# A change to a kernel

A Trainium2 kernel in raw Bass. Each change is traced through the code before it is run; then its result is given, and at the end why.

## The inputs

From the reference program:

~~~python
D_MODEL = 1024
BATCH = 1
SEQ = 512
DEPTH = 2
DEC_BATCH = 1
DEC_SEQ = 32
PAST_LEN = 1024
CHUNK = 64
Q_BLOCK = 128
MLA_HEADS = 8
MLA_D_NOPE = 64
MLA_D_ROPE = 32
MLA_D_V = 64
MLA_Q_RANK = 256
MLA_KV_RANK = 256
MLA_SCALE = (MLA_D_NOPE + MLA_D_ROPE) ** -0.5
ROPE_THETA = 10000.0
MASK_VALUE = -1e30
HG_HEADS = 4
HG_DK = 128
HG_DV = 128
LB_TINY = 1e-30
CM_CHUNK = 128
CM_GROUPS = 4
CM_WIDTH = 512
CM_GROUP_DIM = CM_WIDTH // CM_GROUPS
D_FF = -(-8 * D_MODEL // (3 * 256)) * 256
ALPHA = (2 * DEPTH) ** 0.25
BETA = (8 * DEPTH) ** -0.25
EPS = 1e-5
SPLIT_SIZES = (MLA_Q_RANK, MLA_KV_RANK, MLA_D_ROPE,
               HG_HEADS * HG_DK, HG_HEADS * HG_DK, HG_HEADS * HG_DV, HG_HEADS * HG_DV,
               CM_WIDTH, CM_WIDTH, D_MODEL, D_MODEL, D_MODEL)
D_IN = sum(SPLIT_SIZES)
kernel_name = "hybrid_mla_hgrn2_chunkmlp_stream_step"
~~~

The reference program's inputs, by name, type and shape:

~~~text
x_prompt: float32 [1, 512, 1024]
x_sample: float32 [1, 32, 1024]
cache_mla_ckv: float32 [2, 1, 1024, 256]
cache_mla_krope: float32 [2, 1, 1024, 32]
state_hgrn: float32 [2, 1, 4, 128, 128]
emb_ln_g: float32 [1024]
emb_ln_b: float32 [1024]
w_in: float32 [2, 1024, 6688]
q_norm_g: float32 [2, 256]
w_uq: float32 [2, 256, 768]
w_uk: float32 [2, 256, 8, 64]
kv_norm_g: float32 [2, 256]
w_uv: float32 [2, 256, 8, 64]
hg_lb: float32 [2, 512]
hg_norm_g: float32 [2, 4, 128]
cm_ln_g: float32 [2, 512]
cm_ln_b: float32 [2, 512]
cm_ws: float32 [2, 4, 128, 128]
cm_bs: float32 [2, 4, 128]
w_pa: float32 [2, 512, 1024]
w_pb: float32 [2, 512, 1024]
w_pc: float32 [2, 512, 1024]
w_o: float32 [2, 1024, 1024]
ln1_g: float32 [2, 1024]
ln1_b: float32 [2, 1024]
w_up: float32 [2, 1024, 5632]
w_down: float32 [2, 2816, 1024]
ln2_g: float32 [2, 1024]
ln2_b: float32 [2, 1024]
~~~

## The kernel

This version passes the check below. Parts that the changes do not touch are left out, as marked.

~~~python
from contextlib import ExitStack
import itertools
import numpy as np
import concourse.bass as bass
from concourse import mybir
F32 = mybir.dt.float32
F32R = mybir.dt.float32r
BF16 = mybir.dt.bfloat16
U8 = mybir.dt.uint8
ALU = mybir.AluOpType
ACT = mybir.ActivationFunctionType
AX = mybir.AxisListType
P = 128
DEPTH, D = 2, 1024
NP, NS = 512, 32
T = NP + NS
HALF = T // 2
PAST = 1024
KD = D // P
QR, KVR, ROPE, NOPE, HEADS, DV = 256, 256, 32, 64, 8, 64
QD = NOPE + ROPE
SCALE = QD ** -0.5
MASKED = -1e30
HH, CW, FF = 4, 512, 2816
KF = FF // P
# ... lines 26 to 28 left out
POOL_LO = (1, 3, 5)
LEVELS = [1, 2, 4, 8, 16, 32, 64]
C_CKV, C_KR, C_HQ = QR, QR + KVR, QR + KVR + ROPE
C_HF, C_HI, C_HG, C_CU, C_CV, C_GATE = (C_HQ + 512 * i for i in range(1, 7))
# ... lines 33 to 35 left out
U_UV, U_MB, U_MA, U_WO, U_UP, U_DN, UNITS = 46, 48, 68, 84, 92, 136, 160
# ... lines 37 to 51 left out
def merge_b_order(engine):
# ... lines 53 to 70 left out
    for r in range(4):
        rows_at = {}
# ... lines 73 to 80 left out
            tensor(rows_at[i], "rows", e)
# ... lines 82 to 175 left out
def host_constants():
    i = np.arange(P)
    ident = np.eye(P, dtype=np.float32)
    upper = (i[:, None] <= i[None, :]).astype(np.float32)
    rows = np.zeros((2, 4, T), np.float32)
# ... lines 181 to 198 left out
def program(nc, A, OUT, ctx):
    def sb(name, shape, dt=F32):
        return ctx.enter_context(nc.sbuf_tensor(name, shape, dt))
    xgh, xgl = sb("xh", [P, KD, T + 2], F32R), sb("xl", [P, KD, T + 2], F32R)
# ... lines 203 to 206 left out
    cst = sb("cst", [P, 2 * P + T + 1])
    levelmask = sb("levelmask", [P, len(LEVELS), P], U8)
    ones = sb("ones", [P, 3, P])
    vecs, vcol = sb("vecs", [64, P]), sb("vcol", [P, 64])
    pvec, pcol, lbcol, lbl = sb("pvec", [32, P]), sb("pcol", [P, 32]), sb("lbcol", [P, 4, DEPTH, HH]), sb("lbl", [P, 2, HH])
    tmp, gs = sb("tmp", [P, T]), sb("gs", [P, 2, T])
    small = sb("small", [P, 160])
    ident, upper = cst[:, 0:P], cst[:, P:2 * P]
    rot, late = cst[:, 2 * P:2 * P + T], cst[:, 2 * P + T:2 * P + T + 1]
    ones_d, ones_kv, ones_v = ones[:, 0, :], ones[:, 1, :], ones[:, 2, :]
    V_QG, V_KVG, V_HGG, V_L1G, V_L1B, V_L2G, V_L2B, NV = 0, 2, 4, 8, 16, 24, 32, 40
    V_AG, V_AB = NV, NV + KD
# ... lines 219 to 225 left out
    TOKENS = (0, P, 2 * P, 3 * P, T - P)
# ... lines 227 to 234 left out
    sq = at_off("sq", 115328, [P, 4, T])
    hh, hl = at_off("hh", 17408, [P, KF, T], F32R), at_off("hl", 65280, [P, KF, T], F32R)
    ysum = at_off("ysum", 113152, [P, T])
# ... lines 238 to 248 left out
    S = at_off("S", 101376, [P, 2, HH, P])
# ... lines 250 to 273 left out
    yout = at_off("yout", 17408, [P, 5, D])
    maskin = at_off("maskin", 40000, [P, len(LEVELS), P])
    acc = [ctx.enter_context(nc.psum_tensor(f"acc{i}", [P, 1024], F32)) for i in range(2)]
    ring = ctx.enter_context(nc.psum_tensor("ring", [P, 2048], F32))
    bank = [ring[:, 512 * i:512 * i + 512] for i in range(4)]
    PER = {
# ... lines 280 to 316 left out
    def S_(name):
        if name not in sem:
            sem[name] = ctx.enter_context(nc.semaphore(name))
        return sem[name]
# ... lines 321 to 329 left out
        return S_(name), (16 if name in DMA_SEMS else 1)
    def at(name, layer, k):
        assert k + BEFORE.get(name, 0) > 0 or isinstance(layer, int) and layer > 0, name
        return S_(name), layer * PER[name] + (k + BEFORE.get(name, 0))
    def x_split(layer, k):
        which, k = k // KD, k % KD
# ... lines 336 to 339 left out
    tile_at, group_at = {}, {}
    TILES = 152
    PER["tile_free0"], PER["tile_free1"] = (TILES + 1) // 2, TILES // 2
    GROUPS = PER["group_ready"]
# ... lines 344 to 371 left out
    def tile_freed(name, layer, i=0, per=0):
        t = tile_at[name]
        return at(f"tile_free{t % 2}", layer, t // 2 + 1 + (per // 2) * i)
    def tile_free(name, times=1):
        return inc(f"tile_free{tile_at[name] % 2}", times)
    def group_ready(name, layer):
        return at("group_ready", layer, group_at[name] + 1)
    def group_freed(name, layer):
        g = group_at[name]
        return at(f"group_free{g % 4}", layer, g // 4 + 1)
    def group_free(name):
# ... lines 383 to 394 stand in the diff
        eng.sem_inc(S_(f"{name}_passed"), 1)
    def later_halves(ap, v):
        return ap.rearrange("p (b s m) -> p b s m", s=2, m=LEVELS[v - 1])[:, :, 1, :]
    w_in = A["w_in"].rearrange("l (k p) c -> l p k c", p=P)
    w_gate = A["w_in"][:, :, C_GATE:C_GATE + 3 * D].rearrange("l (k p) (g o c) -> l g o p k c", p=P, g=3, c=P)
    w_pa, w_pb, w_pc, w_o = (A[n].rearrange("l (k p) (o c) -> l o p k c", p=P, c=P) for n in ("w_pa", "w_pb", "w_pc", "w_o"))
    w_up = A["w_up"].rearrange("l (k p) (g f c) -> l g f p k c", p=P, g=2, c=P)
    w_dn = A["w_down"].rearrange("l (k p) (o c) -> l o p k c", p=P, c=P)
    w_uq = A["w_uq"].rearrange("l (k p) (r c) -> l r p k c", p=P, c=2 * QD)
    w_uk = A["w_uk"].rearrange("l (k p) (r h) n -> l r p k (h n)", p=P, h=2)
    w_uv = A["w_uv"].rearrange("l (k p) h v -> l k p (h v)", p=P)
    def raw3(n, k, c, start=0):
        return raw[n % RAW][:, start:start + k * c].rearrange("p (k c) -> p k c", c=c)
# ... lines 408 to 410 left out
    def _(sp):
        def load(l, n, dst, src, i=0, per=0, first=True):
            if first:
                sp.wait_ge(*at("w_lo", l, max(n - RAW + 1, 0) + per * i))
                passed(sp, "sp")
            sp.dma_start(dst, src).then_inc(S_(f"load{n % RAW}"), 16)
        for c in (0, 2):
            sp.dma_start(xin[:, c, :], x_tiles[c]).then_inc(S_(f"xin{c}_load"), 16)
        sp.dma_start(xin[96:128, 4, :], A["x_sample"].rearrange("b t d -> (b t) d")).then_inc(S_("xin4_load"), 16)
        sp.wait_ge(S_("xin3_load"), 16)
        sp.dma_start(raw3(0, 2, 512), w_in[0, :, 0:2, C_CV:C_CV + 512]).then_inc(S_("load0"), 16)
        sp.dma_start(raw3(1, 2, 512), w_in[0, :, 2:4, C_CV:C_CV + 512]).then_inc(S_("load1"), 16)
        for l in layers():
# ... lines 424 to 453 left out
            for n in range(U_MA, U_WO):
                c, part = unit_ma(n)
                if part == 0:
                    load(l, n, raw3(n, KD, P), w_gate[l, 0, c])
                else:
                    load(l, n, raw3(n, 4, P), w_pa[l, c])
            with sp.Fori(0, 2) as i:
                for j in range(4):
                    load(l, U_WO + j, raw3(U_WO + j, KD, P), w_o[l, 4 * i + j], i, 4)
            with sp.Fori(0, KF // 2) as i:
                for j in range(4):
                    load(l, U_UP + j, raw3(U_UP + j, KD, P), w_up[l, j % 2, 2 * i + j // 2], i, 4)
            for c in range(8):
# ... lines 467 to 486 stand in the diff
        ntile = [0]
        def group(name, layer, pro=False):
            g = ngroup[0]
            ngroup[0] += 1
            group_at[name] = g
            if not (pro and g < 4):
                if pro:
                    pe.wait_ge(S_(f"group_free{g % 4}"), g // 4)
                else:
                    pe.wait_ge(*at(f"group_free{g % 4}", layer, g // 4))
            return bank[g % 4]
        def tile(name, layer, i=0, per=0):
            t = ntile[0]
            ntile[0] += 1
            tile_at[name] = t
            pe.wait_ge(*at(f"tile_free{t % 2}", layer, t // 2 + (per // 2) * i))
            return acc[t % 2]
        def unit_ready(layer, n, i=0, per=0):
# ... lines 505 to 512 left out
        def wide(dst, n, ks, hi, lo, k0=0, start=True, stop=True, kw=P, off=0, col=0, ready=None):
# ... lines 514 to 525 left out
        def token_major(layer, first, name):
            dsts = None
            for n in range(4):
# ... lines 529 to 532 left out
                for c in range(5):
                    t0 = c * P if c < 4 else T - P
# ... lines 535 to 562 left out
        ngroup[0] = 0
# ... lines 564 to 587 left out
        def tree_level(layer, v):
# ... lines 589 to 593 left out
            for c in range(5 if v <= 5 else 4):
                g = group(f"tree{v}_{c}", layer)
                w, t0, q0 = (P, c * P, c * P) if c < 4 else (NS, T - P, NP)
# ... lines 597 to 615 left out
        def keys_to_rows(layer, c):
# ... lines 617 to 619 left out
            t0 = c * P if c < 4 else T - P
# ... lines 621 to 650 left out
        def hgrn_sums(layer, c):
            g = group(f"hn{c}", layer)
            pe.wait_ge(*at("h_sq", layer, c + 1))
            t0 = TOKENS[c]
# ... lines 655 to 682 left out
        def latents_to_rows(layer):
            pe.wait_ge(*at("lat_done", layer, 1))
            for c in range(5):
                t0 = c * P if c < 4 else T - P
# ... lines 687 to 693 left out
            for c in range(5):
                t0 = c * P if c < 4 else T - P
# ... lines 696 to 766 left out
        def sample_scores(layer, e):
# ... lines 768 to 772 left out
            for c in range(3):
                g = group(f"ss{e}{c}", layer)
                n = 512 if c < 2 else NS
                ks = slice(512 * c, 512 * c + n)
# ... lines 777 to 810 left out
        def first_norm_squares(layer):
            group("sums0", layer)
            squares = group("squares0", layer)
# ... lines 814 to 816 left out
        def first_norm_sums(layer):
            sums = gbank("sums0")
# ... lines 819 to 822 left out
        def first_norm_last_squares(layer):
            squares = gbank("squares0")
            pe.wait_ge(*at("ln_sq", layer, KD))
# ... lines 826 to 828 left out
        def first_norm_mean(layer, b):
            g = group(f"mean0{b}", layer)
            pe.matmul(g[:, 0:HALF], ones_d, ysum[:, b * HALF:(b + 1) * HALF], start=True, stop=True).then_inc(*inc("group_ready"))
        def first_norm_rstd(layer):
# ... lines 833 to 837 left out
            spread(rest, 0, 79, NS).then_inc(*inc("group_ready"))
        def layer_norm(layer, which):
            sums, squares = group(f"sums{which}", layer), group(f"squares{which}", layer)
            pe.wait_ge(*at("sq_sum", layer, 6 * (which + 1)))
            for c, t0 in enumerate(TOKENS):
                pe.matmul(squares[:, c:c + 1], sq[:, 0, t0:t0 + P], ones_d[:, 0:1], start=c == 0, stop=False, skip_group_check=True)
            pe.wait_ge(*at("res_s", layer, 8 * (which + 1)))
            for c, t0 in enumerate(TOKENS):
                last = pe.matmul(sums[:, c:c + 1], ysum[:, t0:t0 + P], ones_d[:, 0:1], start=c == 0, stop=True, skip_group_check=True)
            last.then_inc(*inc("group_ready"))
            pe.wait_ge(*at("ln_sq", layer, KD * (which + 1)))
            for c, t0 in enumerate(TOKENS):
                last = pe.matmul(squares[:, c:c + 1], sq[:, 3, t0:t0 + P], ones_d[:, 0:1], start=False, stop=True, skip_group_check=True)
            last.then_inc(*inc("group_ready"))
            dst = tile("mean1", layer)
            for b in range(2):
                last = pe.matmul(dst[:, b * 512:b * 512 + HALF], ones_d, ysum[:, b * HALF:(b + 1) * HALF], start=True, stop=True)
            last.then_inc(*inc("ln_stat"))
# ... lines 856 to 861 stand in the diff
            ngroup[0] = ntile[0] = 0
            token_major(l, U_CV, "cv")
            for k in range(4):
                proj(l, U_CU + k, f"cu{k}")
                if k == 0:
                    vector_columns(l)
                if k == 1:
# ... lines 869 to 1016 left out
            t0 = ntile[0]
# ... lines 1018 to 1039 left out
            with pe.Fori(1, KF // 2) as i:
                for j in range(4):
# ... lines 1042 to 1045 left out
                    last.then_inc(*inc("w_used", KF // 2 - 1))
            ntile[0] = t0 + 2 * KF
            for c in range(8):
                for j, (k0, kn) in enumerate(DOWN):
                    n = U_DN + 3 * c + j
                    unit_ready(l, n)
                    if j == 0:
                        dst = tile(f"dn{c}", l)
                    if c == 0:
                        pe.wait_ge(*at("h_lo", l, k0 + kn))
# ... lines 1056 to 1088 stand in the diff
            return act.activation(dst, src, ACT.Copy)
        def loaded(l, n, i=0, per=0):
            act.wait_ge(S_(f"load{n % RAW}"), l * PER[f"load{n % RAW}"] + (LOAD_AT[n] + 4 * per * i))
        def slot_free(l, n, i=0, per=0):
            act.wait_ge(*at("w_used", l, max(n - 1, 0) + per * i))
        def hi_part(l, n, i=0, per=0, times=1, width=SLOT):
            loaded(l, n, i, per)
# ... lines 1096 to 1139 left out
        def gate(l, name, n, k):
# ... lines 1141 to 1143 left out
            act.activation(two(gs[:, k % 2, :]), tile_view(tile_at[f"g{name}{k}"]), ACT.Sigmoid).then_inc(*tile_free(f"g{name}{k}"))
        def early_mean(l, which):
            for b in range(2):
                act.wait_ge(*group_ready(f"early{which}{b}", l))
                copy((gs[:, 0, :] if which else tmp[:, :])[:, b * HALF:(b + 1) * HALF], gbank(f"early{which}{b}")[:, 0:HALF]).then_inc(*group_free(f"early{which}{b}"))
        def square(l, which, k):
            act.wait_ge(*at("ln_centered", l, 7 * which + k + 1))
            if k > 2:
                act.wait_ge(*at("sq_sum", l, 6 * which + k - 2))
            act.activation(sq[:, 1 + (k - 1) % 2 if k else 0, :], y[:, k, :], ACT.Square).then_inc(*inc("ln_sq"))
        def gained_hi(k):
            act.activation(xh[:, k, :], y[:, k, :], ACT.Identity, scale=vcol[:, V_L1G + k:V_L1G + k + 1]).then_inc(*inc("xu_hi"))
        def gain_columns(l):
            copy(xgh[:, :, 0], vcol[:, V_L1G:V_L1G + KD])
            copy(xgh[:, :, 1], vcol[:, V_L1B:V_L1B + KD]).then_inc(*inc("xu_col_hi"))
        def residual_of(l, k):
            act.wait_ge(*at("x_norm", l, k + 1))
            act.activation(y[:, k, :], y[:, k, :], ACT.Identity, bias=vcol[:, V_AB + k:V_AB + k + 1],
                           scale=vcol[:, V_AG + k:V_AG + k + 1]).then_inc(*inc("x_res"))
        def last_square(l, name):
            act.activation(small[:, 80:81], eps, ACT.Sqrt)
            act.wait_ge(*tile_freed(name, l))
            act.activation(sq[:, 3, :], y[:, 7, :], ACT.Square).then_inc(*inc("ln_sq"))
        def norm_std(l, which):
            act.wait_ge(*at("ln_var", l, which + 1))
            act.activation(small[:, 70:75], small[:, 86:91], ACT.Sqrt, bias=eps).then_inc(*inc("ln_std"))
        def first_norm(l):
            last_square(l, "wo7")
            gained_hi(7)
            hi_part(l, U_UP + 1)
            norm_std(l, 0)
            act.wait_ge(*group_ready("rest0", l))
            copy(two(rs[:, :]), wide_group("rstd0")).then_inc(*inc("ln_r"))
# ... lines 1177 to 1182 stand in the diff
            next_hi(l, UNITS + 1)
            act.wait_ge(*at("ln_exact", l, 1))
            copy(two(tmp[:, :]), mean_view(1)).then_inc(*tile_free("mean1"))
            for k in range(KD):
                act.wait_ge(*at("ln_scaled", l, k + 1))
                act.activation(y[:, k, :], y[:, k, :], ACT.Identity, bias=vcol[:, V_L2B + k:V_L2B + k + 1]).then_inc(*inc("ln_biased"))
                act.wait_ge(*at("ln_biased", l, k + 1))
                copy(xh[:, k, :], y[:, k, :]).then_inc(*inc("x_hi"))
        eps = small[:, 95:96]
        def scaled_lo(k):
            act.activation(y[:, k, :], xl[:, k, :].bitcast(F32), ACT.Copy, scale=ALPHA).then_inc(*inc("res_a"))
        def x_to_features(c):
            w, t0, s0 = (P, c * P, 0) if c < 4 else (NS, NP, 96)
            for h in range(2):
                b_ = (2 + 2 * c + h) % 4
                act.wait_ge(S_("pro_group"), 3 + 2 * c + h)
                src = bank[b_][:, :].rearrange("p (k t) -> p k t", k=4)[:, :, s0:s0 + w]
                copy(y[:, 4 * h:4 * h + 4, t0:t0 + w], src).then_inc(S_(f"group_free{b_}"), 1)
        act.dma_start(xin[:, 1, :], x_tiles[1]).then_inc(S_("xin1_load"), 16)
        act.dma_start(pvec[0:8, :], A["emb_ln_g"].rearrange("(k p) -> k p", p=P)).then_inc(S_("xv_load"), 16)
        act.dma_start(pvec[8:16, :], A["emb_ln_b"].rearrange("(k p) -> k p", p=P)).then_inc(S_("xv_load"), 16)
        act.dma_start(pvec[16:24, :], A["hg_lb"].rearrange("l (h p) -> (l h) p", p=P)).then_inc(S_("xv_load"), 16)
        act.dma_start(cst[:, 0:P], A["consts"][:, 0:P]).then_inc(S_("const_load"), 16)
        act.dma_start(xin[:, 3, :], x_tiles[3]).then_inc(S_("xin3_load"), 16)
        act.wait_ge(S_("set_a"), 2)
        for c in range(5):
# ... lines 1209 to 1212 left out
            act.activation(small[:, 40 + c:41 + c], small[:, 11 + 2 * c:12 + 2 * c], ACT.Sqrt, bias=eps).then_inc(S_("emb_std"), 1)
# ... lines 1214 to 1223 left out
        for l in layers():
# ... lines 1225 to 1238 left out
            act.activation(small[:, 40:45], small[:, 10:20].rearrange("p (c s) -> p c s", s=2)[:, :, 1], ACT.Sqrt,
                           bias=eps).then_inc(*inc("cv_std"))
# ... lines 1241 to 1270 left out
            def keys_rows(c):
                act.wait_ge(*group_ready(f"kt{c}", l))
                dst, src = Kt[:, c % 2, :], gbank(f"kt{c}")[:, :]
# ... lines 1274 to 1298 left out
            def hgrn_std(c):
                act.wait_ge(*group_ready(f"hn{c}", l))
                act.activation(small[:, H_STD + HH * c:H_STD + HH * c + HH], gbank(f"hn{c}")[:, 0:HH], ACT.Sqrt,
                               bias=eps).then_inc(*group_free(f"hn{c}"))
# ... lines 1303 to 1356 left out
            def exps(e):
# ... lines 1358 to 1361 left out
                act.activation(prob(e, nk), gbank(f"s{e}")[:, 0:nk], ACT.Exp, bias=small[:, 36 + e % 4:37 + e % 4],
                               scale=SCALE, accum_out=small[:, 32 + e % 4:33 + e % 4]).then_inc(*group_free(f"s{e}"))
# ... lines 1364 to 1367 left out
            for step, *arg in merge_b_order("ACT"):
# ... lines 1369 to 1399 left out
                elif step == "ql_out":
                    pair, = arg
                    act.wait_ge(*group_ready(f"ql{pair}", l))
                    for j in range(2):
                        src = gbank(f"ql{pair}")[:, 0:4 * NS].rearrange("p (k j s) -> p k j s", k=2, j=2)[:, :, j, :]
# ... lines 1405 to 1441 left out
            def sample_heads(e):
                act.wait_ge(*group_ready(f"sa{e}", l))
                src = gbank(f"sa{e}")[0:DV, 0:P].rearrange("p (r j s) -> p r j s", j=2, s=NS)
# ... lines 1445 to 1504 left out
            def up_out(j, f, i, times):
                if j % 2 == 0:
                    act.wait_ge(*at("up_lin", l, 2 * f + 1))
                    act.wait_ge(*at("h_lo", l, f))
                    act.activation(gs[:, 1, :], gs[:, 0, :], ACT.Sigmoid, bias=small[:, UP_COL + 1:UP_COL + 2]).then_inc(*inc("up_sig", times))
                else:
                    act.wait_ge(*at("up_h", l, f + 1))
                    copy(hh[:, f, :], gs[:, 1, :]).then_inc(*inc("h_hi", times))
            for j in range(4):
                hi_part(l, U_UP + j + 2)
                up_out(j, j // 2, 0, 1)
            with act.Fori(1, KF // 2) as i:
                for j in range(4):
                    hi_part(l, U_UP + j + 2, i, 4, KF // 2 - 1)
# ... lines 1519 to 1526 stand in the diff
                    for k in ((0, 1) if c == 0 else (c + 1,) if c < 7 else ()):
# ... lines 1528 to 1537 stand in the diff
            return dve.tensor_tensor(out, a, b, op)
        def f32(ap):
            return ap.bitcast(F32)
        def lo_part(l, n, i=0, per=0, times=1, width=SLOT):
            dve.wait_ge(*at("w_hi", l, n + 1 + per * i))
            tt(wlo[n % 2][:, 0:width], raw[n % RAW][:, 0:width], f32(whi[n % 2][:, 0:width]), ALU.subtract).then_inc(*inc("w_lo", times))
        def negated_lo(out, src, hi):
            dve.scalar_tensor_tensor(out, src, -1.0, hi, ALU.mult, ALU.subtract)
        def next_lo(l, n):
            if n in (U_KR, U_KR + 1):
                dve.wait_ge(*at("w_hi", l, n + 1))
                r = raw3(n, 4, ROPE)
# ... lines 1550 to 1552 left out
                tt(w[:, :, 112:128], r[:, :, 0:16], f32(h[:, :, 112:128]), ALU.subtract).then_inc(*inc("w_lo"))
# ... lines 1554 to 1598 left out
                tt(two(ysum[:, :]), two(ysum[:, :]), tile_view(tile_at[name]), ALU.add).then_inc(*inc("res_s"))
# ... lines 1600 to 1609 left out
        def early_center(l, which, k):
# ... lines 1611 to 1615 left out
            tt(y[:, k, :], y[:, k, :], gs[:, 0, :] if which else tmp[:, :], ALU.subtract).then_inc(*inc("ln_centered" if k < 7 else "ln_ahead"))
# ... lines 1617 to 1619 left out
        def norm_sums(l, which):
            dve.wait_ge(*group_ready(f"sums{which}", l))
            dve.tensor_copy(small[:, 81:86], gbank(f"sums{which}")[:, 0:5]).then_inc(*group_free(f"sums{which}"))
            dve.wait_ge(*group_freed(f"sums{which}", l))
            tt(small[:, 81:86], small[:, 81:86], small[:, 81:86], ALU.mult).then_inc(*inc("ln_square"))
        def norm_var(l, which):
            dve.wait_ge(*group_ready(f"squares{which}", l))
            dve.wait_ge(*at("ln_square", l, which + 1))
            tt(small[:, 86:91], gbank(f"squares{which}")[:, 0:5], small[:, 81:86], ALU.subtract).then_inc(*group_free(f"squares{which}"))
            dve.wait_ge(*group_freed(f"squares{which}", l))
            dve.sem_inc(*inc("ln_var"))
        def norm_rstd(l, which):
            dve.wait_ge(*at("ln_std", l, which + 1))
            dve.reciprocal(small[:, 75:80], small[:, 70:75]).then_inc(*inc("ln_rstd"))
        def first_norm(l):
            norm_sums(l, 0)
            gained_lo(l, 7)
            lo_part(l, U_UP + 1)
            norm_var(l, 0)
            norm_rstd(l, 0)
            dve.wait_ge(*group_ready("mean01", l))
            dve.wait_ge(*at("ln_r", l, 1))
            dve.scalar_tensor_tensor(two(tmp[:, :]), mean_view(0), -1.0, two(rs[:, :]), ALU.mult, ALU.mult).then_inc(*inc("ln_m"))
# ... lines 1643 to 1648 stand in the diff
                    dve.wait_ge(*tile_freed("mean1", l))
                tt(two(y[:, k, :]), two(y[:, k, :]), two(tmp[:, :]) if k else mean_view(1), ALU.subtract).then_inc(*inc("ln_exact"))
            norm_sums(l, 1)
            norm_var(l, 1)
            norm_rstd(l, 1)
            dve.wait_ge(*at("ln_stat", l, 1))
            center(0)
            dve.wait_ge(*at("ln_stat", l, 2))
            rstd = flat_view(tile_at["rstd1"])
            for k in range(KD):
                dve.wait_ge(*at("ln_exact", l, k + 1))
                dve.scalar_tensor_tensor(two(y[:, k, :]), two(y[:, k, :]), vcol[:, V_L2G + k:V_L2G + k + 1], rstd,
                                         ALU.mult, ALU.mult).then_inc(*inc("ln_scaled"))
                if k < KD - 1:
                    center(k + 1)
                if k == 7:
                    dve.wait_ge(*at("ln_scaled", l, KD))
                    dve.sem_inc(*tile_free("rstd1"))
                for j in ((k - 1,) if k < 7 else (6, 7)):
                    if j >= 0 and j not in POOL_LO:
                        dve.wait_ge(*at("x_hi", l, j + 1))
                        tt(xl[:, j, :], y[:, j, :], f32(xh[:, j, :]), ALU.subtract).then_inc(*inc("x_lo_dve"))
                if k == 2:
                    next_lo(l, UNITS + 1)
# ... lines 1673 to 1735 left out
        for l in layers():
# ... lines 1737 to 1759 left out
            def mixed(c):
                dve.wait_ge(*group_ready(f"mix{c}", l))
                w, t0 = (P, c * P) if c < 4 else (NS, NP)
# ... lines 1763 to 1878 left out
            def state_after(c):
# ... lines 1880 to 1884 left out
                if c < 4:
                    dve.wait_ge(*group_freed(f"st{c - 1}", l))
                    src, dst, f0 = S[:, (c - 1) % 2], S[:, c % 2], c * P
                else:
                    dve.wait_ge(*at("s_load", l, 16))
                    src, dst, f0 = S[:, 0], S[:, 0], NP
# ... lines 1891 to 1983 left out
            def rows(e):
# ... lines 1985 to 2054 left out
            for step, *arg in merge_a_order("DVE"):
# ... lines 2056 to 2064 left out
                elif step == "ya_lo":
                    cols = slice(NP, T) if arg[0] else slice(0, NP)
# ... lines 2067 to 2094 left out
            def up_normalised(j, f, i, times):
# ... lines 2096 to 2102 left out
                dve.wait_ge(*tile_freed(f"up{j}", l, i, 4))
                dve.scalar_tensor_tensor(dst, tmp[:, :], small[:, col:col + 1], dst, ALU.mult, ALU.add).then_inc(*inc("up_lin", times))
# ... lines 2105 to 2108 left out
            def up_out(j, f, i, times):
# ... lines 2110 to 2113 left out
                else:
                    dve.wait_ge(*at("h_hi", l, f + 1))
                    tt(hl[:, f, :], gs[:, 1, :], f32(hh[:, f, :]), ALU.subtract).then_inc(*inc("h_lo", times))
# ... lines 2117 to 2120 left out
            with dve.Fori(1, KF // 2) as i:
                for j in range(4):
                    up_normalised(j, 2 * i + j // 2, i, KF // 2 - 1)
                    lo_part(l, U_UP + j + 2, i, 4, KF // 2 - 1)
                    up_out(j, 2 * i + j // 2, i, KF // 2 - 1)
            for c in range(8):
                ahead = (0, 1) if c == 0 else (c + 1,) if c < 7 else ()
                for j in range(3):
                    if j == 0:
                        for k in ahead:
                            times_rstd(k)
# ... lines 2132 to 2148 stand in the diff
        pool.wait_ge(S_("load0"), 16)
        pool.dma_start(cst[:, P:], A["consts"][:, P:]).then_inc(S_("mask_load"), 16)
        pool.dma_start(maskin[:, :, :], A["masks"]).then_inc(S_("mask_load"), 16)
        def f32(ap):
            return ap.bitcast(F32)
        def layer_norm(l, which):
            for k in range(1, 7):
                pool.wait_ge(*at("ln_sq", l, KD * which + k + 1))
                passed(pool, "pool")
                if k > 1:
# ... lines 2159 to 2165 stand in the diff
        for l in layers():
            rows_ = ((V_QG, "q_norm_g", 2), (V_KVG, "kv_norm_g", 2), (V_L1G, "ln1_g", 8), (V_L1B, "ln1_b", 8),
                     (V_L2G, "ln2_g", 8), (V_L2B, "ln2_b", 8))
            for r, name, k in rows_:
                pool.dma_start(vecs[r:r + k, :], A[name].rearrange("l (k p) -> l k p", p=P)[l]).then_inc(S_("vec_load"), 16)
            pool.dma_start(vecs[V_HGG:V_HGG + HH, :], A["hg_norm_g"][l]).then_inc(S_("vec_load"), 16)
            pool.dma_start(wsr[:, :, :], A["cm_ws"].rearrange("l g i j -> l i g j")[l]).then_inc(S_("cm_load"), 16)
            pool.dma_start(cmg[:, :], A["cm_ln_g"].rearrange("(l o) c -> l o c", o=1)[l].broadcast_to([P, CW])).then_inc(S_("cm_load"), 16)
            pool.dma_start(cmb[:, :], A["cm_ln_b"].rearrange("(l o) c -> l o c", o=1)[l].broadcast_to([P, CW])).then_inc(S_("cm_load"), 16)
            pool.dma_start(cbs[:, :], A["cm_bs"].rearrange("(l o) g i -> l o (g i)", o=1)[l].broadcast_to([P, CW])).then_inc(S_("cm_load"), 16)
            pool.wait_ge(*at("cv_done", l, 5))
            passed(pool, "pool")
            pool.dma_start(OUT["v_s"][l, 0], vcm[96:128, 4, :]).then_inc(S_("v_out"), 16)
            pool.wait_ge(*group_freed("st3", l))
            passed(pool, "pool")
            pool.dma_start(OUT["st_p"][l, 0].rearrange("h k v -> k h v"), S[:, 1, :, :]).then_inc(S_("s_out"), 16)
            pool.wait_ge(*group_ready("st3", l))
            passed(pool, "pool")
            pool.dma_start(S[:, 0, :, :], A["state_hgrn"].rearrange("l b h k v -> l (b k) h v")[l]).then_inc(S_("s_load"), 16)
            pool.wait_ge(*group_freed("st4", l))
            passed(pool, "pool")
            pool.dma_start(OUT["st_s"][l, 0].rearrange("h k v -> k h v"), S[:, 0, :, :]).then_inc(S_("s_out"), 16)
# ... lines 2188 to 2190 left out
            for j in range(2):
                pool.dma_start(qp[96:100, j, :], A["mask_rows"][0]).then_inc(S_("mask_rows"), 16)
                pool.dma_start(kp[96:100, j, :], A["mask_rows"][1]).then_inc(S_("mask_rows"), 16)
            pool.wait_ge(*at("s_out", l, 32))
            pool.wait_ge(*at("yb_lo", l, HH))
            passed(pool, "pool")
            pool.dma_start(ctm[:, 0:8, :], A["cache_mla_ckv"].rearrange("l b (c p) r -> l p (b c) r", p=P)[l]).then_inc(S_("c_load"), 16)
            pool.dma_start(krc[:, :, :], A["cache_mla_krope"].rearrange("l b (c p) r -> l p (b c) r", p=P)[l]).then_inc(S_("c_load"), 16)
            pool.wait_ge(*group_freed("krtm", l))
            passed(pool, "pool")
            pool.dma_start(OUT["ckv_p"][l, 0].rearrange("(c p) r -> p c r", p=P), ktm[:, :, :]).then_inc(S_("ktm_out"), 16)
            pool.dma_start(OUT["ckv_s"][l, 0], ctm[96:128, 8, :]).then_inc(S_("ktm_out"), 16)
# ... lines 2203 to 2208 stand in the diff
        pool.wait_ge(*at("s_out", DEPTH, 0))
    wrong = {n: (k, PER.get(n)) for n, k in used.items() if PER.get(n) != k * (16 if n in DMA_SEMS else 1)}
    assert not wrong, wrong
_INS = ["x_prompt", "x_sample", "cache_mla_ckv", "cache_mla_krope", "state_hgrn", "emb_ln_g", "emb_ln_b",
        "w_in", "q_norm_g", "w_uq", "w_uk", "kv_norm_g", "w_uv", "hg_lb", "hg_norm_g", "cm_ln_g", "cm_ln_b",
        "cm_ws", "cm_bs", "w_pa", "w_pb", "w_pc", "w_o", "ln1_g", "ln1_b", "w_up", "w_down", "ln2_g", "ln2_b"]
_OUTS = {"y_p": (1, NP, D), "y_s": (1, NS, D), "ckv_p": (DEPTH, 1, NP, KVR), "kr_p": (DEPTH, 1, NP, ROPE),
         "st_p": (DEPTH, 1, HH, P, P), "ckv_s": (DEPTH, 1, NS, KVR), "kr_s": (DEPTH, 1, NS, ROPE),
         "st_s": (DEPTH, 1, HH, P, P), "v_s": (DEPTH, 1, NS, CW)}
# ... lines 2218 to 2234 left out
~~~

## The check

Each version is built for the chip and then run in the instruction-level simulator with its race detector on. The run must end, and the outputs must be finite and agree with the reference within bounds. A version can fail by a data race, a semaphore race, a deadlock, NaN or inf, wrong values, a read of memory that it has not written, or a refusal by the build. The simulator fills memory that was never written with NaN and refuses most reads of bytes that still belong to an earlier tile. The race detector takes semaphore waits and drains, with what follows from them, as order. Queue order serves between TensorE's matmuls and transposes, except in the row-tile case below; on another engine it does not order a compute instruction's write after an earlier compute instruction's read, whatever the distance. It also counts as data races, when nothing orders them, two engines on one PSUM bank and 32-partition quadrant, reads included; two matmuls from different row tiles of one tiling mode into one bank and quadrant; and two Pool instructions in which different Q7 cores both read or both write the same 16 partitions, the cores being counted from each operand's start partition. A wait on an engine's compute instruction covers its earlier compute instructions. Most reads of SBUF or PSUM bytes last written under another tensor's name are refused, padding included.

## Change 1, to the kernel above

~~~diff
--- before.py
+++ after.py
@@ -383,12 +383,30 @@
         return inc(f"group_free{group_at[name] % 4}")
     def gbank(name):
         return bank[group_at[name] % 4]
-    def rows_at(c, h):
-        if c == 4:
-            return acc[tile_at["yT4"] % 2][:, 512 * h:512 * h + 512]
-        if h == 0:
-            return bank[c][:, :]
-        return acc[tile_at["yT01"] % 2][:, 512 * c:512 * c + 512] if c < 2 else bank[c - 2][:, :]
+    LAST = DEPTH - 1
+    ROWS = ((0, 0), (1, 0), (2, 0), (3, 0), (0, 1), (1, 1), (2, 1), (3, 1), (4, 0), (4, 1))
+    SPREAD = 66
+    gain_rows = (cst[0:SPREAD, 2 * P:2 * P + 512], gs[0:SPREAD, 1, 0:512])
+    gain_split = xgh[:, 0:2, :].rearrange("p k t -> p (k t)")[:, 0:D]
+    token_stats = xgl[:, 2, 0:5 * SPREAD].rearrange("p (c w) -> p c w", w=SPREAD)
+    stat_rows = xgl[:, 3, 0:T]
+    last_gained = tmp[:, :]
+    END = {
+        "scalar": ["gain_hi", *(f"gain{k}" for k in range(7)), "std", "std_hi", "std_hi2", "stat_rows"],
+        "vector": ["gain_lo", "gain7", "mean", "mean_sq", "mean_hi", "mean_hi2", "mean_lo", "var", "rstd", "std_lo", "stat_rows", "sample_stats"],
+        "tensor": ["sums", "squares", "stats_turned", "rows0", "rows1", "sample_stats_turned", *(f"rows{i}" for i in range(2, 10))],
+    }
+    def end_inc(engine, name):
+        return S_(f"end_{engine}"), 1
+    def end_at(engine, name):
+        return S_(f"end_{engine}"), END[engine].index(name) + 1
+    def rows_slot(i):
+        if i in (3, 4, 5, 6):
+            t = tile_at["yA" if i < 5 else "yB"] % 2
+            return acc[t][:, 512 * ((i + 1) % 2):512 * ((i + 1) % 2) + 512]
+        return gbank(f"yT{i % 7}")
+    def rows_of(ap, c):
+        return ap[P - NS:P] if c == 4 else ap
     def used_unit(layer, n):
         return at("w_used", layer, n + 1)
     def passed(eng, name):
@@ -467,20 +485,18 @@
                 for j, (k0, kn) in enumerate(DOWN):
                     n = U_DN + 3 * c + j
                     load(l, n, raw3(n, kn, P), w_dn[l, c, :, k0:k0 + kn, :])
-            for n in range(2):
-                load(l, UNITS + n, raw3(n, 2, 512), w_in[1 - l, :, 2 * n:2 * n + 2, C_CV:C_CV + 512])
-        for h, chunks in enumerate(((0, 1, 2, 3, 4), (4, 0, 1, 2, 3))):
-            for i, c in enumerate(chunks):
-                if i % 2:
-                    sp.wait_ge(S_("y_dve"), 2 * h + i // 2 + 1)
-                else:
-                    sp.wait_ge(S_("y_act"), 3 * h + i // 2 + 1)
-                cols = slice(512 * h, 512 * h + 512)
-                if c < 4:
-                    sp.dma_start(OUT["y_p"][0, c * P:(c + 1) * P, cols], yout[:, c, cols]).then_inc(S_("y_out"), 16)
-                else:
-                    sp.dma_start(OUT["y_s"][0][:, cols], yout[96:128, 4, cols]).then_inc(S_("y_out"), 16)
-        sp.wait_ge(S_("y_out"), 160)
+            for n in range(2 if l < LAST else 0):
+                load(l, UNITS + n, raw3(n, 2, 512), w_in[l + 1, :, 2 * n:2 * n + 2, C_CV:C_CV + 512])
+        y_rows = OUT["y_p"][0].rearrange("(c p) d -> p c d", p=P)
+        for i, (c, h) in enumerate(((0, 0), (2, 0), (0, 1), (2, 1))):
+            sp.wait_ge(S_("y_act"), i + 1)
+            sp.wait_ge(S_("y_dve"), i + 1)
+            cols = slice(512 * h, 512 * h + 512)
+            sp.dma_start(y_rows[:, c:c + 2, cols], yout[:, c:c + 2, cols]).then_inc(S_("y_out"), 16)
+        sp.wait_ge(S_("y_act"), 5)
+        sp.wait_ge(S_("y_dve"), 5)
+        sp.dma_start(OUT["y_s"][0], yout[96:128, 4, :]).then_inc(S_("y_out"), 16)
+        sp.wait_ge(S_("y_out"), 80)
     @block.tensor
     def _(pe):
         ngroup = [0]
@@ -856,6 +872,67 @@
             dst = tile("rstd1", layer)
             pe.wait_ge(*at("ln_rstd", layer, 2))
             row_rstd(dst, 75).then_inc(*inc("ln_stat"))
+        def to_rows(i, ks):
+            c, h = ROWS[i]
+            g, t0 = rows_slot(i), c * P
+            for k in ks:
+                pe.wait_ge(*end_at("scalar" if k < 7 else "vector", f"gain{k}"))
+                src = last_gained if k == 7 else y[:, k, :]
+                pe.matmul(rows_of(g[:, (k % 4) * P:(k % 4 + 1) * P], c), src[:, t0:min(t0 + P, T)], ident,
+                          start=k % 4 == 0, stop=False, skip_group_check=True)
+        def mean_and_bias(i):
+            c, h = ROWS[i]
+            pe.matmul(rows_slot(i), stat_rows[0:SPREAD, TOKENS[c]:TOKENS[c] + P],
+                      gain_split[0:SPREAD, 512 * h:512 * h + 512], start=False, stop=True,
+                      skip_group_check=True).then_inc(*end_inc("tensor", f"rows{i}"))
+        def rows_ahead(layer, j):
+            if j == 0:
+                for i in range(2):
+                    group(f"yT{i}", layer)
+                    to_rows(i, range(4))
+            else:
+                group("yT2", layer)
+                to_rows(2, range(4))
+                tile("yA", layer)
+                to_rows(3, range(4))
+                to_rows(4, (4, 5))
+        def last_norm(layer):
+            stats = group("yStats", layer)
+            pe.wait_ge(*at("sq_sum", layer, 12))
+            for c, t0 in enumerate(TOKENS):
+                pe.matmul(stats[:, c:c + 1], sq[:, 0, t0:t0 + P], ones_d[:, 0:1], start=c == 0, stop=False, skip_group_check=True)
+            pe.wait_ge(*at("res_s", layer, 16))
+            for c, t0 in enumerate(TOKENS):
+                last = pe.matmul(stats[:, 8 + c:9 + c], ysum[:, t0:t0 + P], ones_d[:, 0:1], start=False, stop=True, skip_group_check=True)
+            last.then_inc(*end_inc("tensor", "sums"))
+            tile("yB", layer)
+            to_rows(5, (4, 5, 6))
+            pe.wait_ge(*at("ln_sq", layer, 2 * KD))
+            for c, t0 in enumerate(TOKENS):
+                last = pe.matmul(stats[:, c:c + 1], sq[:, 3, t0:t0 + P], ones_d[:, 0:1], start=False, stop=True, skip_group_check=True)
+            last.then_inc(*end_inc("tensor", "squares"))
+            to_rows(6, (4, 5, 6))
+            to_rows(4, (6,))
+            pe.wait_ge(*end_at("scalar", "std_hi2"))
+            pe.wait_ge(*end_at("vector", "std_lo"))
+            for c in range(4):
+                last = pe.transpose(stats[0:SPREAD, c * P:(c + 1) * P], token_stats[:, c, :].bitcast(F32), ident)
+            last.then_inc(*end_inc("tensor", "stats_turned"))
+            for i in (4, 5, 6):
+                to_rows(i, (7,))
+            pe.wait_ge(*end_at("scalar", "stat_rows"))
+            pe.wait_ge(*end_at("vector", "stat_rows"))
+            for i in range(7):
+                mean_and_bias(i)
+                if i == 1:
+                    pe.transpose(stats[0:SPREAD, 0:NS], token_stats[P - NS:P, 4, :].bitcast(F32),
+                                 ident[P - NS:P, P - NS:P]).then_inc(*end_inc("tensor", "sample_stats_turned"))
+            for i, freed in ((7, ("y_act", 1)), (8, ("y_dve", 1)), (9, ("y_act", 2))):
+                pe.wait_ge(S_(freed[0]), freed[1])
+                to_rows(i, range(4 * ROWS[i][1], 4 * ROWS[i][1] + 4))
+                if i == 8:
+                    pe.wait_ge(*end_at("vector", "sample_stats"))
+                mean_and_bias(i)
         for name in PRIMED["tensor"]:
             pe.sem_inc(S_(name), 1)
         for l in layers():
@@ -1056,33 +1133,14 @@
                     wide(dst, n, kn, hh, hl, k0=k0, start=j == 0, stop=j == 2).then_inc(*inc("w_used"))
                     if c == 1 and j == 0:
                         early_mean(l, 1, "dn0")
-            layer_norm(l, 1)
-            assert ngroup[0] == GROUPS, ngroup
-            assert ntile[0] == TILES, (ntile, TILES)
-        ngroup[0] = ntile[0] = 0
-        rows = [group(f"yT{c}", DEPTH) for c in range(4)]
-        rows.append(tile("yT4", DEPTH)[:, 0:512])
-        for k in range(4):
-            pe.wait_ge(*at("ln_biased", DEPTH - 1, k + 1))
-            for c, t0 in enumerate(TOKENS):
-                last = pe.transpose(rows[c][:, k * P:(k + 1) * P], y[:, k, t0:t0 + P], ident)
-                if k == 3:
-                    last.then_inc(S_("y_group"), 1)
-        for c in (4, 0, 1, 2, 3):
-            if c == 4:
-                g = acc[tile_at["yT4"] % 2][:, 512:1024]
-            elif c < 2:
-                if c == 0:
-                    tile("yT01", DEPTH)
-                g = acc[tile_at["yT01"] % 2][:, 512 * c:512 * c + 512]
+                    if l == LAST and c == 7 and j < 2:
+                        rows_ahead(l, j)
+            if l == LAST:
+                last_norm(l)
             else:
-                pe.wait_ge(S_("y_act" if c == 2 else "y_dve"), 1)
-                g = bank[c - 2]
-            for k in range(4, KD):
-                if c == 4:
-                    pe.wait_ge(*at("ln_biased", DEPTH - 1, k + 1))
-                last = pe.transpose(g[:, (k - 4) * P:(k - 3) * P], y[:, k, TOKENS[c]:TOKENS[c] + P], ident)
-            last.then_inc(S_("y_group"), 1)
+                layer_norm(l, 1)
+                assert ngroup[0] == GROUPS, ngroup
+                assert ntile[0] == TILES, (ntile, TILES)
     @block.scalar
     def _(act):
         def copy(dst, src):
@@ -1177,6 +1235,25 @@
             act.wait_ge(*at("ln_r", l, 1))
             act.sem_inc(*group_free("rstd0"))
             act.sem_inc(*group_free("rest0"))
+        def gained(l, k):
+            act.wait_ge(*at("res_s", l, 8 + (1, 1, 2, 3, 4, 5, 7)[k]))
+            act.wait_ge(*at("ln_sq", l, KD + k + 1))
+            act.activation(y[:, k, :], y[:, k, :], ACT.Identity, scale=vcol[:, V_L2G + k:V_L2G + k + 1]).then_inc(*end_inc("scalar", f"gain{k}"))
+        def rows_out(i):
+            c, h = ROWS[i]
+            act.wait_ge(*end_at("tensor", f"rows{i}"))
+            act.activation(rows_of(yout[:, c, 512 * h:512 * h + 512], c), rows_of(rows_slot(i), c), ACT.Identity,
+                           scale=rows_of(small[:, 75 + c:76 + c], c)).then_inc(S_("y_act"), 1)
+        def last_norm(l):
+            last_square(l, "dn7")
+            act.wait_ge(*end_at("vector", "var"))
+            for dst, name in ((small[:, 70:75], "std"), (token_stats[:, :, 1], "std_hi"), (token_stats[:, :, 65], "std_hi2")):
+                act.activation(dst, small[:, 86:91], ACT.Sqrt, bias=eps).then_inc(*end_inc("scalar", name))
+            act.wait_ge(*end_at("tensor", "stats_turned"))
+            copy(stat_rows[0:SPREAD, 2 * P:4 * P], gbank("yStats")[0:SPREAD, 2 * P:4 * P]).then_inc(*end_inc("scalar", "stat_rows"))
+            act.wait_ge(*end_at("vector", "rstd"))
+            for i in range(0, 10, 2):
+                rows_out(i)
         def second_norm(l):
             last_square(l, "dn7")
             norm_std(l, 1)
@@ -1519,8 +1596,12 @@
                     up_out(j, 2 * i + j // 2, i, KF // 2 - 1)
             for n in range(U_DN, UNITS):
                 c, j = divmod(n - U_DN, 3)
-                if n > U_DN:
+                if U_DN < n < UNITS - 1 or n == UNITS - 1 and l < LAST:
                     next_hi(l, n + 1)
+                if l == LAST and (c, j) == (1, 1):
+                    act.wait_ge(S_("gain_load"), 192)
+                    copy(gain_split[0:SPREAD, 0:512], gain_rows[0])
+                    copy(gain_split[0:SPREAD, 512:1024], gain_rows[1]).then_inc(*end_inc("scalar", "gain_hi"))
                 if j == 0 and c == 1:
                     early_mean(l, 1)
                 if j == 2:
@@ -1528,10 +1609,12 @@
                         residual_of(l, k)
                     for k in ((0, 1) if c == 2 else (c - 1,) if c > 2 else ()):
                         square(l, 1, k)
-            second_norm(l)
-        for i, c in ((0, 0), (2, 2), (4, 4), (5, 4), (7, 1), (9, 3)):
-            act.wait_ge(S_("y_group"), i + 1)
-            copy(yout[:, c, 512 * (i // 5):512 * (i // 5) + 512], rows_at(c, i // 5)).then_inc(S_("y_act"), 1)
+                        if l == LAST:
+                            gained(l, k)
+            if l == LAST:
+                last_norm(l)
+            else:
+                second_norm(l)
     @block.vector
     def _(dve):
         def tt(out, a, b, op):
@@ -1643,6 +1726,39 @@
             dve.wait_ge(*at("ln_m", l, 1))
             for name in ("mean00", "mean01"):
                 dve.sem_inc(*group_free(name))
+        def rows_out(i):
+            c, h = ROWS[i]
+            dve.wait_ge(*end_at("tensor", f"rows{i}"))
+            dve.tensor_scalar(rows_of(yout[:, c, 512 * h:512 * h + 512], c), rows_of(rows_slot(i), c),
+                              rows_of(small[:, 75 + c:76 + c], c), None, ALU.mult).then_inc(S_("y_dve"), 1)
+        def last_norm(l):
+            mean, mean_sq, stats = small[:, 81:86], small[:, 20:25], gbank("yStats")
+            dve.wait_ge(*tile_freed("dn7", l))
+            dve.tensor_scalar(last_gained, y[:, 7, :], vcol[:, V_L2G + 7:V_L2G + 8], None, ALU.mult).then_inc(*end_inc("vector", "gain7"))
+            dve.wait_ge(*end_at("tensor", "sums"))
+            dve.tensor_copy(mean, stats[:, 8:13]).then_inc(*end_inc("vector", "mean"))
+            dve.wait_ge(*end_at("vector", "mean"))
+            tt(mean_sq, mean, mean, ALU.mult).then_inc(*end_inc("vector", "mean_sq"))
+            dve.tensor_scalar(token_stats[:, :, 0], mean, -1.0, None, ALU.mult).then_inc(*end_inc("vector", "mean_hi"))
+            dve.tensor_scalar(token_stats[:, :, 64], mean, -1.0, None, ALU.mult).then_inc(*end_inc("vector", "mean_hi2"))
+            dve.wait_ge(*end_at("vector", "mean_hi"))
+            dve.scalar_tensor_tensor(token_stats[:, :, 32], mean, -1.0, f32(token_stats[:, :, 0]),
+                                     ALU.mult, ALU.subtract).then_inc(*end_inc("vector", "mean_lo"))
+            dve.wait_ge(*end_at("tensor", "squares"))
+            dve.wait_ge(*end_at("vector", "mean_sq"))
+            tt(small[:, 86:91], stats[:, 0:5], mean_sq, ALU.subtract).then_inc(*end_inc("vector", "var"))
+            dve.wait_ge(*end_at("scalar", "std"))
+            dve.reciprocal(small[:, 75:80], small[:, 70:75]).then_inc(*end_inc("vector", "rstd"))
+            dve.wait_ge(*end_at("scalar", "std_hi"))
+            tt(token_stats[:, :, 33], small[:, 70:75], f32(token_stats[:, :, 1]), ALU.subtract).then_inc(*end_inc("vector", "std_lo"))
+            dve.wait_ge(*end_at("tensor", "stats_turned"))
+            dve.tensor_copy(stat_rows[0:SPREAD, 0:2 * P], stats[0:SPREAD, 0:2 * P]).then_inc(*end_inc("vector", "stat_rows"))
+            dve.wait_ge(*end_at("vector", "rstd"))
+            rows_out(1)
+            dve.wait_ge(*end_at("tensor", "sample_stats_turned"))
+            dve.tensor_copy(stat_rows[0:SPREAD, NP:T], stats[0:SPREAD, 0:NS]).then_inc(*end_inc("vector", "sample_stats"))
+            for i in range(3, 10, 2):
+                rows_out(i)
         def second_norm(l):
             def center(k):
                 if k == 1:
@@ -2132,17 +2248,21 @@
                     if j == 1:
                         for k in ahead:
                             less_mean(l, k)
-                    if (c, j) != (0, 0):
+                    if (c, j) not in ((0, 0), (7, 2)) or (c, j) == (7, 2) and l < LAST:
                         next_lo(l, U_DN + 3 * c + j + 1)
+                    if l == LAST and (c, j) == (1, 1):
+                        dve.wait_ge(*end_at("scalar", "gain_hi"))
+                        tt(gain_split[64:66, 0:512], gain_rows[0][64:66], f32(gain_split[64:66, 0:512]), ALU.subtract)
+                        tt(gain_split[64:66, 512:1024], gain_rows[1][64:66], f32(gain_split[64:66, 512:1024]), ALU.subtract).then_inc(*end_inc("vector", "gain_lo"))
                     if (c, j) == (1, 2):
                         early_center(l, 1, 0)
                     if (c, j) == (6, 2):
                         early_center(l, 1, 7)
                 residual(l, 1, c, f"dn{c}", used_unit(l, U_DN + 3 * c + 2))
-            second_norm(l)
-        for i, c in ((1, 1), (3, 3), (6, 0), (8, 2)):
-            dve.wait_ge(S_("y_group"), i + 1)
-            dve.tensor_copy(yout[:, c, 512 * (i // 5):512 * (i // 5) + 512], rows_at(c, i // 5)).then_inc(S_("y_dve"), 1)
+            if l == LAST:
+                last_norm(l)
+            else:
+                second_norm(l)
     @block.gpsimd
     def _(pool):
         pool.memset(xin[0:96, 4, :], 0.0).then_inc(S_("xin_zero"), 1)
@@ -2159,7 +2279,7 @@
                     pool.wait_ge(*at("sq_sum", l, 6 * which + k - 1))
                     passed(pool, "pool")
                 pool.tensor_tensor(sq[:, 0, :], sq[:, 1 + (k - 1) % 2, :], sq[:, 0, :], ALU.add).then_inc(*inc("sq_sum"))
-            for k in POOL_LO if which else ():
+            for k in POOL_LO if which and l < LAST else ():
                 pool.wait_ge(*at("x_hi", l, k + 1))
                 passed(pool, "pool")
                 pool.tensor_tensor(xl[:, k, :], y[:, k, :], f32(xh[:, k, :]), ALU.subtract).then_inc(*inc("x_lo_pool"))
@@ -2203,6 +2323,18 @@
             pool.dma_start(OUT["kr_p"][l, 0].rearrange("(c p) r -> p c r", p=P), krtm[:, 0:4, :]).then_inc(S_("ktm_out"), 16)
             pool.dma_start(OUT["kr_s"][l, 0], krtm[96:128, 4, :]).then_inc(S_("ktm_out"), 16)
             layer_norm(l, 0)
+            if l == LAST:
+                pool.wait_ge(*at("h_lo", l, KF))
+                pool.wait_ge(*used_unit(l, U_DN))
+                for rows in gain_rows:
+                    pool.memset(rows, 0.0).then_inc(S_("gain_zero"), 1)
+                pool.memset(f32(token_stats), 0.0).then_inc(S_("gain_zero"), 1)
+                pool.wait_ge(S_("gain_zero"), 3)
+                passed(pool, "pool")
+                for h, rows in enumerate(gain_rows):
+                    for r in (0, 32, 64):
+                        for i, name in enumerate(("ln2_g", "ln2_b")):
+                            pool.dma_start(rows[r + i:r + i + 1], A[name][l:l + 1, 512 * h:512 * h + 512]).then_inc(S_("gain_load"), 16)
             layer_norm(l, 1)
         pool.wait_ge(*at("v_out", DEPTH, 0))
         pool.wait_ge(*at("ktm_out", DEPTH, 0))
~~~

### Trace

**Step 1. The hunks.**
- Hunk 1 replaces `rows_at` with views `gain_rows` (`cst`, `gs[:,1]`), `gain_split` (`xgh`), `token_stats` and `stat_rows` (`xgl`), `last_gained` (`tmp`), semaphores `end_scalar/vector/tensor`, and `rows_slot`.
- Hunk 2 (SP) drops two prefetch loads in layer 1 and stores the output in five DMAs; `y_out` ends at 80.
- Hunk 3 (PE) adds `to_rows`, `mean_and_bias`, `rows_ahead`, `last_norm`: groups `yT0..2`, `yStats`, tiles `yA`, `yB`.
- Hunk 4 (PE) calls them in layer 1 and removes the final transposes.
- Hunks 5 and 6 (ACT) add `gained`, `rows_out`, `last_norm` and the `gain_hi` copies.
- Hunks 7 and 8 (DVE) add `rows_out`, `last_norm` and `gain_lo`.
- Hunks 9 and 10 (Pool) drop `x_lo_pool` in layer 1, and add three memsets and twelve row DMAs on `gain_load`.

**Step 2. Build.** The tests `l < LAST` and `l == LAST` are Python branches. `layers()`, `inc`, `used` and `PER` are left out, so the final `assert not wrong` cannot be evaluated. New compute operands start at partitions 0, 64 or 96. The two SBUF inputs of each `gain_lo` subtraction both start at 64. Pool touches only SBUF. `mean_and_bias` has K=66, M=128, N=512, one bank. No printed operand is illegal.

**Step 3. Removed work in layer 1.** Loads `UNITS`, `UNITS+1` go. `next_hi(l, n+1)` at `n == UNITS-1`, `next_lo` at `(7, 2)` and those inside `second_norm` go with them. Pool's `x_hi` waits go with `POOL_LO if which and l < LAST`. No printed wait is left without its increment.

**Step 4. Gain rows.** Can the memsets hit live data? `gs[:,1]` is last read by `tt(hl[:, f, :], gs[:, 1, :], ...)`, covered by `at("h_lo", l, KF)`. `xgl[:,2]` and `xgh[:,0:2]` feed the up matmuls, and `used_unit(l, U_DN)` is a later PE increment. The DMAs follow `wait_ge(gain_zero, 3)`. Their count is 2×3×2 = 12, and 12×16 = 192, the value ACT waits for, which is the full total. `gain_lo` waits `gain_hi`. PE's later wait on vector `stat_rows` covers `gain_lo`. Sizes: 1024 ≤ 2×546, 330 ≤ 546, 544 ≤ 546. This place holds.

**Step 5. Banks.** `yT0`, `yT1`, `yT2`, `yStats` are four consecutive groups, so four distinct ring banks, each after the wait for the group four earlier. `yA` is the tile after `dn7` and waits for `dn6` to be freed; `yB` waits for `dn7`. The column offset `512*((i+1)%2)` gives 0, 512, 0, 512 for i = 3, 4, 5, 6. Rows 7, 8, 9 reuse `yT0`, `yT1`, `yT2` behind `y_act` 1, `y_dve` 1, `y_act` 2, which are `rows_out(0)`, `(1)`, `(2)`. Each reuse is guarded by its reader.

**Step 6. `rows_ahead` and `gained`.** At c=7, j=0 PE needs `gain0..3`; at j=1 `gain4`, `gain5`. ACT issues k=0,1 at c=2, k=5 at (6,2), k=6 at (7,2). `gain5` waits `res_s` 13 and `ln_sq` 14, and the printed lines tie neither to `dn7`. `gain6` is first needed in `last_norm`. No cycle appears here. The body of `residual` is left out, so the `res_s` counts (1,1,2,3,4,5,7) cannot be matched to readers of `y`.

**Step 7. The `yStats` bank, sums against squares.** The old `layer_norm` used `sums` and `squares` in two groups, hence two banks. Now both lie in `stats`: columns 0:5 and 8:13, all 128 partitions. Is DVE's read of the sums ordered against PE's second squares write?
- DVE: `wait_ge(end_at("tensor","sums"))`, then `tensor_copy(mean, stats[:, 8:13])`, incrementing `end_vector` to 3.
- PE after `sums`: `tile("yB")` waits for `dn7` freed; `to_rows(5, (4,5,6))` waits `end_scalar` 6, 7, 8; then `at("ln_sq", layer, 16)`; then five matmuls into `stats[:, c:c+1]`.
- `dn7` is freed before DVE's `last_norm`, whose first line waits on it. `ln_sq` 16 comes from `last_square`, which waits only `tile_freed("dn7")`. The gains wait on `res_s` and `ln_sq`. None of these follows `end_vector` 3.
- In the other direction, DVE waits for `squares` only after `mean_lo`, several instructions past the copy.

PE's first wait on a later `end_vector` value is `std_lo`, after the squares matmuls. The Trainium skill, "PSUM — Partial Sum Buffer", states that two engines on one bank and quadrant collide even at disjoint columns. The DVE read and the PE write are unordered on every schedule: a data race.

**Step 8. The `yStats` bank, the two `stat_rows` copies.** The four transposes wait `std_hi2` and `std_lo`, which cover DVE's `var` read. After `stats_turned`, ACT runs `copy(stat_rows[0:SPREAD, 2*P:4*P], gbank("yStats")[0:SPREAD, 2*P:4*P])` and DVE runs `tensor_copy(stat_rows[0:SPREAD, 0:2*P], stats[0:SPREAD, 0:2*P])`. Both wait only on `end_tensor` 3. ACT's wait on vector `rstd` (9) comes after its copy and is below `stat_rows` (11); DVE's last scalar wait is `std_hi`, before ACT's copy. Both read partitions 0 to 65 of one bank, and the check counts reads against reads. This is a second race, met later than step 7.

**Step 9. Sample rows.** The transpose of `token_stats[96:128, 4, :]` into `stats[0:66, 0:32]` follows PE's waits on both `stat_rows` increments. For rows 8 and 9, `to_rows` starts the group on partitions 96:128 only. `mean_and_bias` then adds on all 128 partitions; 0:96 accumulate onto finite old rows, and `rows_of` never reads them. `stat_rows[:, 416:544]` is complete after the `sample_stats` wait at i=8.

**Step 10. Arithmetic.** The result is rstd·(y·g − mean·g + std·b). Rows 0 and 1 give hi·hi, rows 32 and 33 lo·hi, rows 64 and 65 hi·lo; the other rows are zeroed on both sides. In `stats`, `start=c == 0` clears the bank's bits, so the sums at columns 8:13 overwrite and the squares at 0:5 accumulate. The values agree with the layer norm.

**Step 11. Stores.** ACT emits rows 0,2,4,6,8 and DVE rows 1,3,5,7,9. Store i waits for i+1 on both semaphores: pairs (0,1), (2,3), (4,5), (6,7) match `(0,0)`, `(2,0)`, `(0,1)`, `(2,1)`, and count 5 covers `yout[96:128, 4, :]`. Five DMAs give 80. `yout` overlays `hh`, but its writes follow `rows{i}`, a PE increment after all down matmuls.

**Step 12. Weighing.** A refusal at build would come first, but it would rest on lines that are left out. Among the printed lines, the race of step 7 is certain and earliest, and step 8 would follow it. The forecast is a data race on the `yStats` PSUM bank, between DVE's `mean` copy and PE's last squares matmuls.

Verdict before the run: it fails with a data race (chance of passing: 7 in 100).

### Result

The version failed with a data race.

~~~text
PsumBankConflict: PSUM bank conflict (core 0): PE WRITE(ring) and the earlier DVE READ(ring) both use PSUM bank 5, partitions 0-31, and nothing orders them: the earlier instruction is DVE instruction #1859 and engine PE is only synchronized with DVE instructions through #1857.
Prior Instruction I-19637 : DVE TensorCopy wait:S[end_tensor]>=1 out=[dt.float32@small_set+81:[[160, 128], [1, 5]]] in=[dt.float32@ring_set+520:[[2048, 128], [1, 5]]]  update:S[end_vector]++1
Current Instruction I-13842 :  PE Matmult wait:S[ln_sq]>=32 out=[dt.float32@ring_set+512:[[2048, 128], [1, 1]]] in=[dt.float32@ones_set:[[384, 128], [1, 1]], dt.float32@sq_53_set+1632:[[2176, 128], [1, 128]]] start_tensor_calc=False stop_tensor_calc=True tile_size=(128, 128) tile_position=(0, 0) 
~~~

## Trying a fix

Step 7: the DVE TensorCopy at `ring_set+520` (#1859) reads `stats[:, 8:13]`; the PE Matmult at `ring_set+512` writes squares there, synchronized only through #1857. PE needs `mean` before those squares. Step 8's paired reads need order too, so DVE waits for ACT's copy.

~~~diff
--- before.py
+++ after.py
@@ -908,4 +908,5 @@
             tile("yB", layer)
             to_rows(5, (4, 5, 6))
+            pe.wait_ge(*end_at("vector", "mean"))
             pe.wait_ge(*at("ln_sq", layer, 2 * KD))
             for c, t0 in enumerate(TOKENS):
@@ -1753,4 +1754,5 @@
             tt(token_stats[:, :, 33], small[:, 70:75], f32(token_stats[:, :, 1]), ALU.subtract).then_inc(*end_inc("vector", "std_lo"))
             dve.wait_ge(*end_at("tensor", "stats_turned"))
+            dve.wait_ge(*end_at("scalar", "stat_rows"))
             dve.tensor_copy(stat_rows[0:SPREAD, 0:2 * P], stats[0:SPREAD, 0:2 * P]).then_inc(*end_inc("vector", "stat_rows"))
             dve.wait_ge(*end_at("vector", "rstd"))
~~~

`end_vector` 3 puts the squares writes after the mean read; it needs only `sums`, which PE has already signalled. `end_scalar` 12 puts DVE's `stat_rows` read after ACT's, and ACT's copy waits on nothing later from DVE. No cycle and no changed increment count results. The remaining risk is a race the first one hid, perhaps in the left-out body of `residual` or an earlier use of reused memory. The printed lines make passing likely. Chance of passing: 86 in 100.

The patched version passed the check.

The run confirms both added waits together; the second was not tested alone, and nothing was run on a chip. The patch cures the PE-against-DVE race, and orders step 8's two reads, which the check would also count. It gives up the overlap of the two `stat_rows` copies. The forecast's "it needs only `sums`" is false: DVE first waits for `dn7` to be freed, as PE already has.

## Why change 1 failed

The rule comes from the Trainium skill, "PSUM — Partial Sum Buffer": two engines on one bank and quadrant at once collide, even at disjoint columns. In the passing kernel `layer_norm` was protected by `sums` and `squares` being two groups, hence two banks. By that page, a chip is harmed too whenever the two overlap in time: status 1004, and colliding reads mostly return wrong data (not run).

The trace in hindsight. Step 7 decided it. Step 1 misnumbers the hunks: the diff has eleven, so ACT's are 5 to 7, DVE's 8 and 9, and Pool's 10 and 11; nothing later rests on those numbers.

Step 8's second fault, ACT and DVE both reading `yStats`, was shown by no message; the patched version keeps both `stat_rows` copies and makes DVE's wait for ACT's. Steps 2 and 6 rested on left-out lines (`layers()`, `PER`, `residual`); the runs settle that the build accepted the kernel, and the patched version's pass leaves no fault there that the check finds. Step 4 says that its place holds but never checks the memset of `cst` against the readers of `rot`, which are left out; for that memset too only the pass speaks.

To carry over. When a change merges two PSUM results that had separate banks into one bank, list the accesses to that bank and check that any two from different engines in the same quadrant, reads included, are ordered by waits, directly or through a chain of them, even at disjoint columns.
